# A change to a kernel

A Trainium2 kernel in Tile for eight cores. Each change is traced through the code before it is run; then its result is given, and at the end why.

## The inputs

From the reference program:

~~~python
D_MODEL = 1024
BATCH = 1
SEQ = 256
DEPTH = 2
N_MIXERS = 3
D_HEAD = 64
ROT_DIM = D_HEAD // 4
ROPE_THETA = 500000.0
D_FF = 2816
PLE_DIM = 256
RMS_EPS = 1e-6
NEG_INF = -1e30
N_NORMS = 8
A_PAIRS = ((128, 1), (512, 4), (2048, 16))
A_HEADS = 8
A_BLOCK = 64
B_HEADS = 16
B_KV_HEADS = 4
B_RADIUS = 128
B_BLOCK = 128
C_HEADS = 16
GRID_W = 64
NA_ROWS = 8
NA_COLS = 16
NA_QC = 16
NA_KC = 2 * NA_QC
kernel_name = "hybrid_dilated_swa_natten_macaron"
_drawn_inputs = setup_float32
def setup_float32(seed: int = 0) -> dict:
    key = jax.random.key(0)
    ks = jax.random.split(key, 16)
    f32 = jnp.float32
    def dense(k, shape, fan_in):
        return jax.random.normal(k, shape, f32) * (fan_in ** -0.5)
    n_a = len(range(0, DEPTH, N_MIXERS))
    n_b = len(range(1, DEPTH, N_MIXERS))
    n_c = len(range(2, DEPTH, N_MIXERS))
    ng = len(A_PAIRS)
    return {
        "x": jax.random.normal(ks[0], (BATCH, SEQ, D_MODEL), f32),
        "p": jax.random.normal(ks[1], (DEPTH, BATCH, SEQ, PLE_DIM), f32),
        "norm_g": 1.0 + 0.02 * jax.random.normal(ks[2], (DEPTH, N_NORMS, D_MODEL), f32),
        "ffn_wi": dense(ks[3], (DEPTH, 2, D_MODEL, 2 * D_FF), D_MODEL),
        "ffn_wo": dense(ks[4], (DEPTH, 2, D_FF, D_MODEL), D_FF),
        "ple_proj": dense(ks[5], (DEPTH, PLE_DIM, D_MODEL), PLE_DIM),
        "ple_gate": dense(ks[6], (DEPTH, D_MODEL, D_MODEL), D_MODEL),
        "a_wqkv": dense(ks[7], (n_a, D_MODEL, 3 * ng * A_HEADS * D_HEAD), D_MODEL),
        "a_wo": dense(ks[8], (n_a, A_HEADS * D_HEAD, D_MODEL), A_HEADS * D_HEAD),
        "b_wqkv": dense(ks[9], (n_b, D_MODEL, (B_HEADS + 2 * B_KV_HEADS) * D_HEAD), D_MODEL),
        "b_wo": dense(ks[10], (n_b, B_HEADS * D_HEAD, D_MODEL), B_HEADS * D_HEAD),
        "b_sink": 0.5 * jax.random.normal(ks[11], (n_b, B_HEADS), f32),
        "c_wqkv": dense(ks[12], (n_c, D_MODEL, 3 * C_HEADS * D_HEAD), D_MODEL),
        "c_wo": dense(ks[13], (n_c, C_HEADS * D_HEAD, D_MODEL), C_HEADS * D_HEAD),
        "c_rpb": 0.1 * jax.random.normal(ks[14], (n_c, C_HEADS, 2 * NA_ROWS - 1, 2 * NA_COLS - 1), f32),
    }
def setup_float32(seed=0):
    import zlib
    import numpy as np
    out = dict(_drawn_inputs(seed))
    spreads = {}
    factors = {'b_sink': 8.0}
    for name, (base, spread) in spreads.items():
        noise = np.random.default_rng([zlib.crc32(name.encode()), seed]).standard_normal(out[name].shape)
        drawn = base * np.exp(spread * noise) if base else spread * noise
        out[name] = __import__('jax').numpy.asarray(drawn.astype(out[name].dtype))
    for name, factor in factors.items():
        out[name] = (out[name] * factor).astype(out[name].dtype)
    return out
def setup_inputs():
    return {k: jnp.asarray(v).astype(jnp.bfloat16) for k, v in setup_float32(0).items()}
~~~

## The kernel

This version passes the check below. Lines that stand in the diff are not repeated here, as marked.

~~~python
import numpy as np
import concourse.bass as bass
from concourse import mybir
BF = mybir.dt.bfloat16
F32 = mybir.dt.float32
ACT = mybir.ActivationFunctionType
ALU = mybir.AluOpType
AX = mybir.AxisListType
D = 1024
FFC = 352
EPS = 1e-6
NEG = -1e30
FT = ((0, 128), (128, 128), (256, 96))
def input_shard_spec():
    return {}
def _positions():
    t = np.zeros((2, 128), np.int64)
    for h in range(2):
        for r in range(8):
            for i in range(16):
                t[h, r * 16 + i] = 16 * i + 2 * r + h
    return t
def _consts():
    import ml_dtypes
    pos = _positions()
    inv = 500000.0 ** (-np.arange(0, 16, 2, dtype=np.float32) / 16)
    rope = np.zeros((128, 2, 2, 16), np.float32)
    for h in range(2):
        ang = pos[h].astype(np.float32)[:, None] * inv[None, :].astype(np.float32)
        c, s = np.cos(ang), np.sin(ang)
        rope[:, h, 0, 0:8] = c
        rope[:, h, 0, 8:16] = c
        rope[:, h, 1, 0:8] = -s
        rope[:, h, 1, 8:16] = s
    ma = np.zeros((128, 2, 512), np.float32)
    mb = np.zeros((128, 2, 512), np.float32)
    for h in range(2):
        q = pos[h][:, None]
        for kt in range(2):
            k = pos[kt][None, :]
            ma[:, h, kt * 128:(kt + 1) * 128] = np.where(np.abs(q - k) <= 64, 0, NEG)
            vb = np.where(np.abs(q - k) <= 128, 0, NEG)
            mb[:, h, kt * 128:(kt + 1) * 128] = vb
            mb[:, h, 256 + kt * 128:256 + (kt + 1) * 128] = vb
        k = pos[h][None, :]
        ma[:, h, 256:384] = np.where((q % 4) == (k % 4), 0, NEG)
        ma[:, h, 384:512] = np.where((q % 16) == (k % 16), 0, NEG)
    cst = np.concatenate(
        [np.eye(128, dtype=np.float32), ma.reshape(128, -1), mb.reshape(128, -1)], axis=1
    ).astype(ml_dtypes.bfloat16)
    return cst, rope.reshape(128, 64)
def kernel(tc, ins, outs):
    nc = tc.nc
    out = outs[0]
    cst_np, rope_np = _consts()
    cst_d = nc.inline_tensor(cst_np, name="cstb")
# ... lines 57 to 80 stand in the diff
        nc.scalar.dma_start(out=cst[:, 0:128], in_=cst_d[:, 0:128])
        gn = ap.tile([16, D], BF, name="gn")
        nc.scalar.dma_start(out=gn[:], in_=ins["norm_g"].rearrange("l n d -> (l n) d"))
        xo = [ap.tile([16, D], BF, name=f"xo{h}") for h in range(2)]
        xr = ins["x"][0].rearrange("(i r) d -> r i d", i=16)
        wi = [[None, None], [None, None]]
        wo = [[None, None], [None, None]]
# ... lines 88 to 98 stand in the diff
        for h in range(2):
# ... lines 100 to 159 stand in the diff
            nc.scalar.activation(ss[:], ss[:], ACT.Ln, scale=1.0 / D, bias=EPS)
# ... lines 161 to 166 stand in the diff
            for d in range(8):
                src = p2[:, d * 128:(d + 1) * 128].rearrange("p (r i) -> p r i", r=8)
                if d % 2:
# ... lines 170 to 178 stand in the diff
            r = sp.tile([128, 16], F32, name="rstd")
# ... lines 180 to 203 stand in the diff
                s = sems.pop(0)
                inc = cc.remote_dma_broadcast_einops(
                    dst[:].rearrange("p r d i -> p r (d i)"), src[:].rearrange("p d i -> p (d i)"),
                    remote_sem=s, repeat="R p f -> S p R f")
                cc.wait_inc(s, inc, acquire=[dst[:]])
            def alltoall(dst, src):
                s = sems.pop(0)
                inc = cc.remote_dma_broadcast_einops(dst, src, remote_sem=s, rearrange="R p S f -> S p R f")
                cc.wait_inc(s, inc, acquire=[dst])
            def ffn(h, l, f, hn, k):
                w1, w2 = wi[l][f], wo[l][f]
                hd = []
                for j, (o, n) in enumerate(FT):
                    p_ = ps()
# ... lines 218 to 236 stand in the diff
                    pv = p_[:].rearrange("p (d t) -> p d t", d=4)
                    for dd in range(4):
                        d = b * 4 + dd
                        for j, (o, n) in enumerate(FT):
                            nc.tensor.matmul(pv[:, dd, :], w2[0:n, j, d * 128:(d + 1) * 128], hd[j][0:n],
                                             start=(j == 0), stop=(j == 2))
                    for q in range(2):
                        dst = snd[:, :, b * 4 + q * 2:b * 4 + q * 2 + 2, :].rearrange("p s d i -> p d s i")
                        src = pv[:, q * 2:q * 2 + 2, :].rearrange("p d (s i) -> p d s i", s=8)
                        if q:
# ... lines 247 to 396 stand in the diff
                    nc.tensor.transpose(tp[:, k * 16:(k + 1) * 16], po[l][h][:, k * 128:(k + 1) * 128], ident[0:16, 0:16])
                pT = sp.tile([128, 2, 16], BF, name="pT")
                nc.vector.tensor_copy(pT[:].rearrange("p a b -> p (a b)"), tp[:, 0:32])
                e = ps()
# ... lines 401 to 460 stand in the diff
                    nc.tensor.transpose(p_[:, d * 128:(d + 1) * 128], hr[:, d, :], ident)
                ob = ap.tile([128, D], BF, name=f"ob{h}", tag=f"xt{h}")
                nc.vector.tensor_copy(ob[:, 0:512], p_[:, 0:512])
# ... lines 464 to 466 stand in the diff
~~~

## The check

Each version is built for the chip and then run in the instruction-level simulator with its race detector on. The run must end, and the outputs must be finite and agree with the reference within bounds. A version can fail by a data race, a semaphore race, a deadlock, NaN or inf, wrong values, a read of memory that it has not written, or a refusal by the build. The simulator fills memory that was never written with NaN and refuses most reads of bytes that still belong to an earlier tile. Tile gives a tile its slot at its first write; tiles of one tag take their slots in the order in which the code first writes them, while other ready work may be reordered; a deadlock over slots is found when the kernel is built.

## Change 1, to the kernel above

~~~diff
--- before.py
+++ after.py
@@ -57,24 +57,31 @@
     rope_d = nc.inline_tensor(rope_np, name="ropef")
     pid = nc.sync.partition_id()
     off = pid * 2
+    ET = mybir.EngineType
     with (
         tc.sbuf_pool(name="w", bufs=1) as wp,
         tc.sbuf_pool(name="a", bufs=1) as ap,
         tc.sbuf_pool(name="s", bufs=3) as sp,
         tc.psum_pool(name="p", bufs=8) as pp,
     ):
+        gate_on = [None]
         def ld(t, src):
-            return nc.sync.dma_start(out=t, in_=src)
+            i = nc.sync.dma_start(out=t, in_=src)
+            if gate_on[0] is not None:
+                tc.add_manual_dep(i.ins, gate_on[0].ins.name,
+                                  mybir.DependencyInfo(mybir.DependencyClass.Sync, mybir.DependencyReason.DATA),
+                                  reason="spread the weight loads")
+            return i
         def ps(dtype=F32):
             n = 512 if dtype == F32 else 1024
             return pp.tile([128, n], dtype, name="ps", tag="ps")
+        nc.scalar.preload_act_table_set("natural_log_exp_and_others")
         cst = wp.tile([128, 128 + 2048], BF, name="cst")
         ident = cst[:, 0:128]
         rope = wp.tile([128, 2, 2, 16], F32, name="rope")
         ones = wp.tile([128, 128], BF, name="ones")
         nc.vector.memset(ones[:], 1.0 / D)
         xt = [ap.tile([128, D], BF, name=f"xt{h}") for h in range(2)]
-        nc.scalar.preload_act_table_set("natural_log_exp_and_others")
         x4 = ins["x"][0].rearrange("(i r h) d -> h r i d", i=16, r=8, h=2)
         for h in range(2):
             nc.scalar.dma_start(out=xt[h][:], in_=x4[h])
@@ -88,11 +95,12 @@
         def load_wi(l, f):
             j = (2 * l + f) % 3
             wi[l][f] = wp.tile([128, 8, 2 * FFC], BF, name=f"wi{l}{f}", tag=f"wi{j}")
-            wo[l][f] = wp.tile([128, 3, D], BF, name=f"wo{l}{f}", tag=f"wo{j}")
             src = ins["ffn_wi"][l, f].rearrange("(k p) (g c) -> p k g c", p=128, g=2)
             for g in range(2):
                 ld(wi[l][f][:, :, g * FFC:(g + 1) * FFC], src[:, :, g, bass.ds(pid * FFC, FFC)])
         def load_wo(l, f):
+            j = (2 * l + f) % 3
+            wo[l][f] = wp.tile([128, 3, D], BF, name=f"wo{l}{f}", tag=f"wo{j}")
             for j, (o, n) in enumerate(FT):
                 ld(wo[l][f][0:n, j, :], ins["ffn_wo"][l, f, bass.ds(pid * FFC + o, n), :])
         load_wi(0, 0)
@@ -100,60 +108,88 @@
             ld(xo[h][:], xr[bass.ds(off + h, 1)].rearrange("o i d -> (o i) d"))
         load_wo(0, 0)
         ld(rope[:].rearrange("p a b c -> p (a b c)"), rope_d[:, :])
-        aqkv = wp.tile([128, 8, 576], BF, name="aqkv")
+        aqkv = wp.tile([128, 8, 576], BF, name="aqkv", tag="aqkv")
         aw = ins["a_wqkv"][0].rearrange("(k p) (j c) -> p k j c", p=128, c=512)
-        for j in range(9):
-            ld(aqkv[:, :, j * 64:(j + 1) * 64], aw[:, :, j, bass.ds(pid * 64, 64)])
-        ld(cst[:, 128:], cst_d[:, 128:])
-        awo = wp.tile([64, 8, D], BF, name="awo")
-        ld(awo[:], ins["a_wo"][0].rearrange("(r p) d -> p r d", p=64))
-        load_wi(0, 1)
-        load_wo(0, 1)
+        awo = wp.tile([128, 4, D], BF, name="awo", tag="awo")
+        bw_ = {}
         po = [[ap.tile([16, 256], BF, name=f"po{l}{h}") for h in range(2)] for l in range(2)]
         pr = ins["p"].rearrange("l o (i r) c -> l r (o i) c", i=16)
-        for l in range(2):
+        snk = ap.tile([128, 2], BF, name="snk")
+        pg = [None, None]
+        pj = [None, None]
+        def load_aqkv(j0, j1):
+            for j in range(j0, j1):
+                ld(aqkv[:, :, j * 64:(j + 1) * 64], aw[:, :, j, bass.ds(pid * 64, 64)])
+        def load_misc():
+            ld(cst[:, 128:], cst_d[:, 128:])
+            ld(snk[:], ins["b_sink"][:, bass.ds(pid * 2, 2)].partition_broadcast(128).rearrange("p o c -> p (o c)"))
+        def load_awo():
+            ld(awo[:], ins["a_wo"][0].rearrange("(r p) d -> p r d", p=128))
+        def load_po(l):
             for h in range(2):
                 ld(po[l][h][:], pr[l, bass.ds(off + h, 1)].rearrange("o i d -> (o i) d"))
-        pg = [None, None]
-        pj = [None, None]
-        def load_ple(l):
-            pg[l] = wp.tile([128, 8, D], BF, name=f"pg{l}", tag="pg")
             pj[l] = wp.tile([128, 2, D], BF, name=f"pj{l}", tag="pj")
             ld(pj[l][:], ins["ple_proj"][l].rearrange("(k p) d -> p k d", p=128))
-            ld(pg[l][:], ins["ple_gate"][l].rearrange("(k p) d -> p k d", p=128))
-        load_ple(0)
-        load_wi(1, 0)
-        load_wo(1, 0)
-        snk = ap.tile([128, 2], BF, name="snk")
-        ld(snk[:], ins["b_sink"][:, bass.ds(pid * 2, 2)].partition_broadcast(128).rearrange("p o c -> p (o c)"))
-        def load_b():
+        def load_pg(l, q):
+            if q == 0:
+                pg[l] = wp.tile([128, 8, D], BF, name=f"pg{l}", tag="pg")
+            src = ins["ple_gate"][l].rearrange("(k p) d -> p k d", p=128)
+            ld(pg[l][:, q * 4:q * 4 + 4, :], src[:, q * 4:q * 4 + 4, :])
+        def load_bqkv():
             bqkv = wp.tile([128, 8, 256], BF, name="bqkv", tag="aqkv")
             bw = ins["b_wqkv"][0].rearrange("(k p) c -> p k c", p=128)
             ld(bqkv[:, :, 0:128], bw[:, :, bass.ds(pid * 128, 128)])
             ld(bqkv[:, :, 128:192], bw[:, :, bass.ds((pid // 2) * 64 + 1024, 64)])
             ld(bqkv[:, :, 192:256], bw[:, :, bass.ds((pid // 2) * 64 + 1280, 64)])
-            bwo = wp.tile([128, 8, D], BF, name="bwo", tag="awo")
-            ld(bwo[:], ins["b_wo"][0].rearrange("(r p) d -> p r d", p=128))
-            return bqkv, bwo
+            bw_["qkv"] = bqkv
+        def load_bwo(q):
+            if q == 0:
+                bw_["wo"] = wp.tile([128, 8, D], BF, name="bwo")
+            ld(bw_["wo"][:, q * 4:q * 4 + 4, :], ins["b_wo"][0].rearrange("(r p) d -> p r d", p=128)[:, q * 4:q * 4 + 4, :])
+        LOADS = {
+            ("f0", 0, 0, 0): [lambda: load_aqkv(0, 9)],
+            ("f0", 0, 0, 1): [load_misc, load_awo],
+            ("m1", 0, 0): [lambda: load_wi(0, 1)],
+            ("m1", 0, 1): [lambda: load_wo(0, 1), lambda: load_po(0)],
+            ("v", 0, 0): [lambda: load_pg(0, 0)],
+            ("f0", 0, 1, 0): [lambda: load_pg(0, 1)],
+            ("f2", 0, 1, 0): [lambda: load_wi(1, 0)],
+            ("f0", 0, 1, 1): [lambda: load_wo(1, 0)],
+            ("q", 0, 1): [load_bqkv],
+            ("f0", 1, 0, 0): [lambda: load_bwo(0)],
+            ("f0", 1, 0, 1): [lambda: load_bwo(1), lambda: load_wi(1, 1)],
+            ("m1", 1, 0): [lambda: load_wo(1, 1), lambda: load_po(1)],
+            ("v", 1, 0): [lambda: load_pg(1, 0)],
+            ("f0", 1, 1, 0): [lambda: load_pg(1, 1)],
+        }
+        def gate(key, inst):
+            fs = LOADS.pop(key, None)
+            if fs:
+                gate_on[0] = inst
+                for f in fs:
+                    f()
+                gate_on[0] = None
         qpad = [ap.tile([128, 4, 128], BF, name=f"qpad{h}") for h in range(2)]
         for h in range(2):
             nc.gpsimd.memset(qpad[h][:], 0.0)
-        gps = ps(BF)
-        for d in range(8):
-            nc.tensor.transpose(gps[:, d * 16:(d + 1) * 16], gn[:, d * 128:(d + 1) * 128], ident[0:16, 0:16])
         gT = ap.tile([128, 8, 16], F32, name="gT")
-        nc.vector.tensor_copy(gT[:].rearrange("p a b -> p (a b)"), gps[:, 0:128])
-        for j in (1, 5, 9, 13):
-            nc.vector.tensor_scalar(gT[:, :, j], gT[:, :, j], 0.5, None, ALU.mult)
         def G(l, n, w=16):
             return gT[:, :, l * 8 + n].unsqueeze(2).to_broadcast([128, 8, w])
         hT = [ap.tile([128, 8, 16], F32, name=f"hT{h}") for h in range(2)]
         hn0 = [ap.tile([128, 8, 8, 16], BF, name=f"hn0{h}") for h in range(2)]
-        for h in range(2):
-            p_ = ps(BF)
+        NS = 2 * (5 + 1 + 6)
+        ag_t = {(k, h): ap.tile([128, 8, 8, 16], BF, name=f"ag{k}{h}") for k in range(6) for h in range(2)}
+        aa_t = {(k, h): ap.tile([128, 8, 8, 16], BF, name=f"aa{k}{h}") for k in range(4) for h in range(2)}
+        ao_t = {(k, h): ap.tile([128, 8, 16], BF, name=f"ao{k}{h}") for k in range(2) for h in range(2)}
+        shared = [t[:] for t in (*ag_t.values(), *aa_t.values(), *ao_t.values())]
+        def setup_g():
+            gps = ps(BF)
             for d in range(8):
-                nc.tensor.transpose(p_[:, d * 16:(d + 1) * 16], xo[h][:, d * 128:(d + 1) * 128], ident[0:16, 0:16])
-            nc.vector.tensor_copy(hT[h][:].rearrange("p a b -> p (a b)"), p_[:, 0:128])
+                nc.tensor.transpose(gps[:, d * 16:(d + 1) * 16], gn[:, d * 128:(d + 1) * 128], ident[0:16, 0:16])
+            nc.vector.tensor_copy(gT[:].rearrange("p a b -> p (a b)"), gps[:, 0:128])
+            for j in (1, 5, 9, 13):
+                nc.vector.tensor_scalar(gT[:, :, j], gT[:, :, j], 0.5, None, ALU.mult)
+        def setup_x(h):
             sq = sp.tile([128, D], BF, name="sqx", tag="snd")
             ss = sp.tile([128, 1], F32, name="ssx")
             nc.scalar.activation(sq[:], xt[h][:], ACT.Square, accum_out=ss[:])
@@ -161,6 +197,8 @@
             nc.scalar.activation(ss[:], ss[:], ACT.Exp, scale=-0.5)
             xn = sp.tile([128, D], BF, name="xn", tag="snd")
             nc.vector.tensor_scalar(xn[:], xt[h][:], ss[:], None, ALU.mult)
+            return xn
+        def setup_hn(h, xn):
             p2 = ps(BF)
             for d in range(8):
                 nc.tensor.transpose(p2[:, d * 128:(d + 1) * 128], xn[:, d * 128:(d + 1) * 128], ident)
@@ -170,9 +208,12 @@
                     nc.vector.tensor_scalar(hn0[h][:, :, d, :], src, gT[:, d, 0:1], None, ALU.mult)
                 else:
                     nc.scalar.activation(hn0[h][:, :, d, :], src, ACT.Copy, scale=gT[:, d, 0:1])
-        def rstd(src):
-            sq = sp.tile([128, 8, 16], BF, name="sq")
-            nc.scalar.activation(sq[:], src, ACT.Square)
+        def setup_h(h):
+            p_ = ps(BF)
+            for d in range(8):
+                nc.tensor.transpose(p_[:, d * 16:(d + 1) * 16], xo[h][:, d * 128:(d + 1) * 128], ident[0:16, 0:16])
+            nc.vector.tensor_copy(hT[h][:].rearrange("p a b -> p (a b)"), p_[:, 0:128])
+        def rstd(sq):
             p_ = ps()
             for d in range(8):
                 nc.tensor.matmul(p_[:, 0:16], ones[:], sq[:, d, :], start=(d == 0), stop=(d == 7))
@@ -180,24 +221,24 @@
             nc.scalar.activation(r[:], p_[:, 0:16], ACT.Ln, bias=EPS)
             nc.scalar.activation(r[:], r[:], ACT.Exp, scale=-0.5)
             return r[:].unsqueeze(1).to_broadcast([128, 8, 16])
-        def residual(h, y, l, n):
+        def square(src):
+            sq = sp.tile([128, 8, 16], BF, name="sq")
+            nc.scalar.activation(sq[:], src, ACT.Square)
+            return sq
+        def gain(y, g):
             yg = sp.tile([128, 8, 16], F32, name="yg")
-            nc.vector.tensor_tensor(yg[:], y, G(l, n), ALU.mult)
-            r = rstd(y)
-            nc.vector.tensor_tensor(yg[:], yg[:], r, ALU.mult)
-            nc.vector.tensor_tensor(hT[h][:], hT[h][:], yg[:], ALU.add)
-        def prenorm(h, l, n):
-            hg = sp.tile([128, 8, 16], F32, name="hg")
-            nc.vector.tensor_tensor(hg[:], hT[h][:], G(l, n), ALU.mult)
-            r = rstd(hT[h][:])
-            hn = sp.tile([128, 8, 16], BF, name="hn")
-            nc.vector.tensor_tensor(hn[:], hg[:], r, ALU.mult)
-            return hn
-        NS = 2 * (5 + 1 + 6)
-        ag_t = {(k, h): ap.tile([128, 8, 8, 16], BF, name=f"ag{k}{h}") for k in range(6) for h in range(2)}
-        aa_t = {(k, h): ap.tile([128, 8, 8, 16], BF, name=f"aa{k}{h}") for k in range(4) for h in range(2)}
-        ao_t = {(k, h): ap.tile([64 * (k + 1), 8, 16], BF, name=f"ao{k}{h}") for k in range(2) for h in range(2)}
-        shared = [t[:] for t in (*ag_t.values(), *aa_t.values(), *ao_t.values())]
+            nc.vector.tensor_tensor(yg[:], y, g, ALU.mult)
+            return yg
+        def sigmoid_den(u):
+            nc.vector.tensor_scalar(u, u, 1e19, 1.0, ALU.min, ALU.add)
+            nc.scalar.activation(u, u, ACT.Ln)
+            nc.scalar.activation(u, u, ACT.Exp, scale=-1.0)
+        kA = ap.tile([128, 2, 128], BF, name="kA")
+        kB = ap.tile([128, 2, 128], BF, name="kB")
+        vA = [ap.tile([128, 3, 2, 64], BF, name=f"vA{h}") for h in range(2)]
+        vB = [ap.tile([128, 64], BF, name=f"vB{h}") for h in range(2)]
+        sk = ap.tile([128, 2], F32, name="sk")
+        nsk = ap.tile([128, 2], F32, name="nsk")
         with tc.collective(replica_groups=[list(range(8))], shared_outs=shared, sems=NS) as cc:
             sems = list(cc.sems)
             def allgather(dst, src):
@@ -218,19 +259,22 @@
                     pv = p_[:, 0:256].rearrange("p (g t) -> p g t", g=2)
                     for g in range(2):
                         for d in range(8):
-                            nc.tensor.matmul(
+                            mm = nc.tensor.matmul(
                                 pv[0:n, g, :].rearrange("p (r i) -> p r i", r=8),
                                 w1[:, d, g * FFC + o:g * FFC + o + n], hn[:, :, d, :],
                                 start=(d == 0), stop=(d == 7))
+                            if g == 0 and d == 0:
+                                gate((f"f{j}", l, f, h), mm)
                     u = sp.tile([128, 128], F32, name="u")
                     nc.scalar.activation(u[0:n], pv[0:n, 0, :], ACT.Exp, scale=-1.0)
                     gs = sp.tile([128, 128], F32, name="gs")
-                    nc.vector.tensor_scalar(u[0:n], u[0:n], 1.0, None, ALU.add)
-                    nc.vector.reciprocal(u[0:n], u[0:n])
+                    sigmoid_den(u[0:n])
                     nc.vector.tensor_tensor(gs[0:n], u[0:n], pv[0:n, 0, :], ALU.mult)
                     t = sp.tile([128, 128], BF, name="hd", tag=f"hd{j}")
                     nc.vector.tensor_tensor(t[0:n], gs[0:n], pv[0:n, 1, :], ALU.mult)
                     hd.append(t)
+                    yield
+                w2 = wo[l][f]
                 snd = sp.tile([128, 8, 8, 16], BF, name="snd")
                 for b in range(2):
                     p_ = ps()
@@ -247,150 +291,179 @@
                             nc.scalar.activation(dst, src, ACT.Copy)
                         else:
                             nc.vector.tensor_copy(dst, src)
+                    if b == 0:
+                        yield
                 rcv = aa_t[k, h]
                 alltoall(rcv[:].rearrange("p r d i -> p r (d i)"), snd[:].rearrange("p r d i -> p r (d i)"))
+                yield
                 p_ = ps()
                 for r in range(8):
                     nc.tensor.matmul(p_[:, 0:128], ident, rcv[:, r, :, :].rearrange("p d i -> p (d i)"),
                                      start=(r == 0), stop=(r == 7))
                 return p_[:, 0:128].rearrange("p (d i) -> p d i", d=8)
+            def norms(h, y, l, n, res):
+                sq = square(y)
+                yg = gain(y, G(l, n))
+                yield
+                r = rstd(sq)
+                nc.vector.tensor_tensor(yg[:], yg[:], r, ALU.mult)
+                nc.vector.tensor_tensor(hT[h][:], hT[h][:], yg[:], ALU.add)
+                if l == 1 and n == 7:
+                    return
+                sq = square(hT[h][:])
+                n2 = (l * 8 + n + 1)
+                hg = gain(hT[h][:], G(n2 // 8, n2 % 8))
+                yield
+                r = rstd(sq)
+                hn = sp.tile([128, 8, 16], BF, name="hn")
+                nc.vector.tensor_tensor(hn[:], hg[:], r, ALU.mult)
+                res.append(hn)
             def rope_units(h, src, dst, n):
                 cb = rope[:, h, 0, :].unsqueeze(1).to_broadcast([128, n, 16])
                 sb = rope[:, h, 1, :].unsqueeze(1).to_broadcast([128, n, 16])
                 t1 = sp.tile([128, 6, 16], F32, name="t1")
                 t2 = sp.tile([128, 6, 16], F32, name="t2")
+                nc.scalar.activation(dst[:, :, 16:64], src[:, :, 16:64], ACT.Copy)
                 nc.vector.tensor_tensor(t1[:, 0:n, :], src[:, :, 0:16], cb, ALU.mult)
                 nc.vector.tensor_tensor(t2[:, 0:n, 0:8], src[:, :, 8:16], sb[:, :, 0:8], ALU.mult)
                 nc.vector.tensor_tensor(t2[:, 0:n, 8:16], src[:, :, 0:8], sb[:, :, 8:16], ALU.mult)
                 nc.vector.tensor_tensor(dst[:, :, 0:16], t1[:, 0:n, :], t2[:, 0:n, :], ALU.add)
-                nc.scalar.activation(dst[:, :, 16:64], src[:, :, 16:64], ACT.Copy)
-            def softmax_T(sps, nh, sink=None):
-                w = 512 // nh
-                mx = sp.tile([128, 2], F32, name="mx")
-                nm = sp.tile([128, 2], F32, name="nm")
-                den = sp.tile([128, 2], F32, name="den")
-                nc.vector.tensor_reduce(mx[:, 0:nh], sps[:].rearrange("p (g k) -> p g k", g=nh), AX.X, ALU.max)
-                nc.vector.tensor_scalar(nm[:, 0:nh], mx[:, 0:nh], -0.125, None, ALU.mult)
-                if sink is not None:
-                    nc.vector.tensor_tensor(nm[:], nm[:], sink[1][:], ALU.min)
-                P = sp.tile([128, 512], BF, name="P")
-                for g in range(nh):
-                    nc.scalar.activation(P[:, g * w:(g + 1) * w], sps[:, g * w:(g + 1) * w], ACT.Exp,
-                                         scale=0.125, bias=nm[:, g:g + 1], accum_out=den[:, g:g + 1])
-                if sink is not None:
-                    es = sp.tile([128, 2], F32, name="es")
-                    nc.vector.tensor_tensor(es[:], nm[:], sink[0][:], ALU.add)
-                    nc.scalar.activation(es[:], es[:], ACT.Exp)
-                    nc.vector.tensor_tensor(den[:], den[:], es[:], ALU.add)
-                nc.vector.reciprocal(den[:, 0:nh], den[:, 0:nh])
-                for g in range(nh):
-                    nc.vector.tensor_scalar(P[:, g * w:(g + 1) * w], P[:, g * w:(g + 1) * w], den[:, g:g + 1], None, ALU.mult)
-                tp = ps(BF)
-                for k in range(4):
-                    nc.tensor.transpose(tp[:, k * 128:(k + 1) * 128], P[:, k * 128:(k + 1) * 128], ident)
-                PT = sp.tile([128, 4, 128], BF, name="PT")
-                pf = PT[:].rearrange("p a b -> p (a b)")
-                nc.vector.tensor_copy(pf[:, 0:256], tp[:, 0:256])
-                nc.scalar.activation(pf[:, 256:512], tp[:, 256:512], ACT.Copy)
-                return PT
             def regroup(hn):
                 t = sp.tile([128, 8, 128], BF, name="hr", tag="hr", bufs=2)
                 for q in range(2):
                     nc.vector.tensor_copy(t[:, q * 4:q * 4 + 4, :].rearrange("p d (r i) -> p d r i", r=8),
                                           hn[:, :, q * 4:q * 4 + 4, :].rearrange("p r d i -> p d r i"))
                 return t
-            def mixer_a(hns):
-                k01 = ap.tile([128, 2, 128], BF, name="k01")
-                vt = [None] * 2
-                for h in range(2):
-                    hn = regroup(hns[h])
-                    pq, pv = ps(), ps()
-                    for d in range(8):
-                        nc.tensor.matmul(pq[:, 0:384], hn[:, d, :], aqkv[:, d, 0:384], start=(d == 0), stop=(d == 7))
-                    for d in range(8):
-                        nc.tensor.matmul(pv[:, 0:192], hn[:, d, :], aqkv[:, d, 384:576], start=(d == 0), stop=(d == 7))
-                    qk = sp.tile([128, 6, 64], BF, name="qk")
-                    rope_units(h, pq[:, 0:384].rearrange("p (u c) -> p u c", u=6), qk[:], 6)
-                    vt[h] = ap.tile([128, 3, 64], BF, name=f"va{h}")
-                    nc.vector.tensor_copy(vt[h][:].rearrange("p a b -> p (a b)"), pv[:, 0:192])
-                    tp = ps(BF)
-                    qf = qk[:].rearrange("p a b -> p (a b)")
-                    nc.tensor.transpose(tp[:, 0:128], qf[:, 0:128], ident)
-                    nc.tensor.transpose(tp[:, 128:256], qf[:, 192:320], ident)
-                    nc.tensor.transpose(tp[0:64, 256:384], qf[:, 128:192], ident)
-                    nc.tensor.transpose(tp[0:64, 384:512], qf[:, 320:384], ident)
-                    nc.vector.tensor_copy(qpad[h][0:64, 0, :], tp[0:64, 0:128])
-                    nc.scalar.activation(k01[:, h, :], tp[:, 128:256], ACT.Copy)
-                    nc.vector.tensor_copy(qpad[h][64:128, 1, :], tp[64:128, 0:128])
-                    nc.vector.tensor_copy(qpad[h][0:64, 2:4, :].rearrange("p a b -> p (a b)"), tp[0:64, 256:512])
-                ys = []
-                for h in range(2):
-                    s = ps()
-                    nc.tensor.matmul(s[:], ident, cst[:, 128 + 512 * h:128 + 512 * (h + 1)], start=True, stop=False, skip_group_check=True)
-                    nc.tensor.matmul(s[:, 0:256], qpad[h][:, 0, :], k01[:].rearrange("p a b -> p (a b)"), start=False, stop=False, skip_group_check=True)
-                    nc.tensor.matmul(s[:, 256:384], qpad[h][:, 1, :], k01[:, h, :], start=False, stop=False, skip_group_check=True)
-                    nc.tensor.matmul(s[:, 384:512], qpad[h][:, 2, :], qpad[h][:, 3, :], start=False, stop=True, skip_group_check=True)
-                    PT = softmax_T(s, 1)
-                    o = ps()
-                    vs = (vt[0][:, 0, :], vt[1][:, 0, :], vt[h][:, 1, :], vt[h][:, 2, :])
-                    for k in range(4):
-                        nc.tensor.matmul(o[0:64, 0:128], vs[k], PT[:, k, :], start=(k == 0), stop=(k == 3))
-                    so = sp.tile([64, 128], BF, name="soa")
-                    nc.vector.tensor_copy(so[:], o[0:64, 0:128])
-                    rc = ao_t[0, h]
-                    alltoall(rc[:], so[:].rearrange("p (s i) -> p s i", s=8))
-                    ys.append(out_proj(rc, awo))
-                return ys
-            def out_proj(rc, w):
+            def softmax(s, nh, sink, P, di):
+                w = 512 // nh
+                nm = sp.tile([128, 2], F32, name="nm")
+                den = sp.tile([128, 2], F32, name="den")
+                nc.vector.tensor_reduce(nm[:, 0:nh], s[:].rearrange("p (g k) -> p g k", g=nh), AX.X, ALU.max, negate=True)
+                if sink:
+                    nc.vector.tensor_tensor(nm[:], nm[:], nsk[:], ALU.min)
+                for g in range(nh):
+                    nc.scalar.activation(P[:, g * w:(g + 1) * w], s[:, g * w:(g + 1) * w], ACT.Exp,
+                                         bias=nm[:, g:g + 1], accum_out=den[:, g:g + 1])
+                if sink:
+                    es = sp.tile([128, 2], F32, name="es")
+                    nc.vector.tensor_tensor(es[:], nm[:], sk[:], ALU.add)
+                    nc.scalar.activation(es[:], es[:], ACT.Exp)
+                    nc.vector.tensor_tensor(den[:], den[:], es[:], ALU.add)
+                nc.vector.reciprocal(den[:, 0:nh], den[:, 0:nh])
+                for g in range(nh):
+                    nc.vector.tensor_scalar(di[:, g, :], ident, den[:, g:g + 1], None, ALU.mult)
+            def transpose_p(P, di, nh):
+                tp = ps()
+                for k in range(4):
+                    nc.tensor.matmul(tp[:, k * 128:(k + 1) * 128], P[:, k * 128:(k + 1) * 128], di[:, k * nh // 4, :], start=True, stop=True)
+                PT = sp.tile([128, 4, 128], BF, name="PT")
+                pf = PT[:].rearrange("p a b -> p (a b)")
+                nc.vector.tensor_copy(pf[:, 0:256], tp[:, 0:256])
+                nc.scalar.activation(pf[:, 256:512], tp[:, 256:512], ACT.Copy)
+                return PT
+            def mixer_a(h, hnr):
+                hn = regroup(hnr)
+                pq, pv = ps(), ps()
+                for d in range(8):
+                    mm = nc.tensor.matmul(pq[:, 0:384], hn[:, d, :], aqkv[:, d, 0:384], start=(d == 0), stop=(d == 7))
+                    if d == 0:
+                        gate(("m1", 0, h), mm)
+                for d in range(8):
+                    nc.tensor.matmul(pv[:, 0:192], hn[:, d, :], aqkv[:, d, 384:576], start=(d == 0), stop=(d == 7))
+                qk = sp.tile([128, 6, 64], BF, name="qk")
+                rope_units(h, pq[:, 0:384].rearrange("p (u c) -> p u c", u=6), qk[:], 6)
+                pvv = pv[:, 0:192].rearrange("p (a b) -> p a b", a=3)
+                nc.vector.tensor_copy(vA[h][:], pvv.unsqueeze(2).to_broadcast([128, 3, 2, 64]))
+                yield
+                tp = ps(BF)
+                qf = qk[:].rearrange("p a b -> p (a b)")
+                nc.tensor.transpose(tp[:, 0:128], qf[:, 0:128], ident)
+                nc.tensor.transpose(tp[:, 128:256], qf[:, 192:320], ident)
+                nc.tensor.transpose(tp[0:64, 256:384], qf[:, 128:192], ident)
+                nc.tensor.transpose(tp[0:64, 384:512], qf[:, 320:384], ident)
+                nc.scalar.activation(kA[:, h, :], tp[:, 128:256], ACT.Copy)
+                nc.vector.tensor_scalar(qpad[h][0:64, 0, :], tp[0:64, 0:128], 0.125, None, ALU.mult)
+                nc.vector.tensor_scalar(qpad[h][64:128, 1, :], tp[64:128, 0:128], 0.125, None, ALU.mult)
+                nc.vector.tensor_scalar(qpad[h][0:64, 2, :], tp[0:64, 256:384], 0.125, None, ALU.mult)
+                nc.scalar.activation(qpad[h][0:64, 3, :], tp[0:64, 384:512], ACT.Copy)
+                yield
+                s = ps()
+                nc.tensor.matmul(s[:], ident, cst[:, 128 + 512 * h:128 + 512 * (h + 1)], start=True, stop=False, skip_group_check=True)
+                nc.tensor.matmul(s[:, 256:384], qpad[h][:, 1, :], kA[:, h, :], start=False, stop=False, skip_group_check=True)
+                nc.tensor.matmul(s[:, 384:512], qpad[h][:, 2, :], qpad[h][:, 3, :], start=False, stop=False, skip_group_check=True)
+                nc.tensor.matmul(s[:, 0:256], qpad[h][:, 0, :], kA[:].rearrange("p a b -> p (a b)"), start=False, stop=True, skip_group_check=True)
+                P = sp.tile([128, 512], BF, name="P")
+                di = sp.tile([128, 2, 128], BF, name="di")
+                softmax(s, 1, False, P, di)
+                yield
+                PT = transpose_p(P, di, 1)
+                yield
+                o = ps()
+                vs = (vA[0][:, 0], vA[1][:, 0], vA[h][:, 1], vA[h][:, 2])
+                for k in range(4):
+                    mm = nc.tensor.matmul(o[:, 0:128], vs[k].rearrange("p a b -> p (a b)"), PT[:, k, :], start=(k == 0), stop=(k == 3))
+                gate(("v", 0, h), mm)
+                so = sp.tile([128, 128], BF, name="so")
+                nc.vector.tensor_copy(so[:], o[:, 0:128])
+                rc = ao_t[0, h]
+                alltoall(rc[:], so[:].rearrange("p (s i) -> p s i", s=8))
+                yield
+                oc = sp.tile([128, 4, 16], BF, name="oc")
+                rv = rc[:].rearrange("p (j e) i -> p j e i", e=2)
+                nc.vector.tensor_copy(oc[0:64], rv[0:64, :, 0, :])
+                nc.scalar.activation(oc[64:128], rv[64:128, :, 1, :], ACT.Copy)
+                return out_proj(oc, awo, 4)
+            def out_proj(rc, w, n):
                 y = ps()
                 yv = y[:, 0:128].rearrange("p (d i) -> p d i", d=8)
                 for d in range(8):
-                    for r in range(8):
-                        nc.tensor.matmul(yv[:, d, :], w[:, r, d * 128:(d + 1) * 128], rc[:, r, :], start=(r == 0), stop=(r == 7))
+                    for r in range(n):
+                        nc.tensor.matmul(yv[:, d, :], w[:, r, d * 128:(d + 1) * 128], rc[:, r, :], start=(r == 0), stop=(r == n - 1))
                 return yv
-            def mixer_b(hns):
-                bqkv, bwo = bw_[0]
-                kT = ap.tile([128, 2, 128], BF, name="kTb")
-                vt = [None] * 2
-                for h in range(2):
-                    hn = regroup(hns[h])
-                    pq = ps()
-                    for d in range(8):
-                        nc.tensor.matmul(pq[:, 0:256], hn[:, d, :], bqkv[:, d, :], start=(d == 0), stop=(d == 7))
-                    qk = sp.tile([128, 4, 64], BF, name="qkb")
-                    rope_units(h, pq[:, 0:192].rearrange("p (u c) -> p u c", u=3), qk[:, 0:3, :], 3)
-                    nc.vector.tensor_copy(qk[:, 3, :], qk[:, 2, :])
-                    vt[h] = ap.tile([128, 64], BF, name=f"vb{h}")
-                    nc.vector.tensor_copy(vt[h][:], pq[:, 192:256])
-                    tp = ps(BF)
-                    qf = qk[:].rearrange("p a b -> p (a b)")
-                    nc.tensor.transpose(tp[:, 0:128], qf[:, 0:128], ident)
-                    nc.tensor.transpose(tp[:, 128:256], qf[:, 128:256], ident)
-                    nc.vector.tensor_copy(qpad[h][0:64, 0, :], tp[0:64, 0:128])
-                    nc.vector.tensor_copy(qpad[h][64:128, 1, :], tp[64:128, 0:128])
-                    nc.scalar.activation(kT[:, h, :], tp[:, 128:256], ACT.Copy)
-                sk = ap.tile([128, 2], F32, name="sk")
-                nsk = ap.tile([128, 2], F32, name="nsk")
-                nc.vector.tensor_copy(sk[:], snk[:])
-                nc.vector.tensor_scalar(nsk[:], snk[:], -1.0, None, ALU.mult)
-                ys = []
-                for h in range(2):
-                    s = ps()
-                    nc.tensor.matmul(s[:], ident, cst[:, 1152 + 512 * h:1152 + 512 * (h + 1)], start=True, stop=False, skip_group_check=True)
-                    for j in range(2):
-                        nc.tensor.matmul(s[:, j * 256:(j + 1) * 256], qpad[h][:, j, :],
-                                         kT[:].rearrange("p a b -> p (a b)"), start=False, stop=(j == 1), skip_group_check=True)
-                    PT = softmax_T(s, 2, (sk, nsk))
-                    so = sp.tile([128, 128], BF, name="sob")
-                    o = ps()
-                    for j in range(2):
-                        for k in range(2):
-                            nc.tensor.matmul(o[j * 64:(j + 1) * 64, 0:128], vt[k][:], PT[:, j * 2 + k, :], start=(k == 0), stop=(k == 1))
-                    nc.vector.tensor_copy(so[:], o[:, 0:128])
-                    rc = ao_t[1, h]
-                    alltoall(rc[:], so[:].rearrange("p (s i) -> p s i", s=8))
-                    ys.append(out_proj(rc, bwo))
-                return ys
+            def mixer_b(h, hnr):
+                bqkv = bw_["qkv"]
+                hn = regroup(hnr)
+                pq = ps()
+                for d in range(8):
+                    mm = nc.tensor.matmul(pq[:, 0:256], hn[:, d, :], bqkv[:, d, :], start=(d == 0), stop=(d == 7))
+                    if d == 0:
+                        gate(("m1", 1, h), mm)
+                qk = sp.tile([128, 4, 64], BF, name="qkb")
+                rope_units(h, pq[:, 0:192].rearrange("p (u c) -> p u c", u=3), qk[:, 0:3, :], 3)
+                nc.vector.tensor_copy(qk[:, 3, :], qk[:, 2, :])
+                nc.vector.tensor_copy(vB[h][:], pq[:, 192:256])
+                yield
+                tp = ps(BF)
+                qf = qk[:].rearrange("p a b -> p (a b)")
+                nc.tensor.transpose(tp[:, 0:128], qf[:, 0:128], ident)
+                nc.tensor.transpose(tp[:, 128:256], qf[:, 128:256], ident)
+                nc.scalar.activation(kB[:, h, :], tp[:, 128:256], ACT.Copy)
+                nc.vector.tensor_scalar(qpad[h][0:64, 0, :], tp[0:64, 0:128], 0.125, None, ALU.mult)
+                nc.vector.tensor_scalar(qpad[h][64:128, 1, :], tp[64:128, 0:128], 0.125, None, ALU.mult)
+                yield
+                s = ps()
+                nc.tensor.matmul(s[:], ident, cst[:, 1152 + 512 * h:1152 + 512 * (h + 1)], start=True, stop=False, skip_group_check=True)
+                for j in range(2):
+                    nc.tensor.matmul(s[:, j * 256:(j + 1) * 256], qpad[h][:, j, :],
+                                     kB[:].rearrange("p a b -> p (a b)"), start=False, stop=(j == 1), skip_group_check=True)
+                P = sp.tile([128, 512], BF, name="P")
+                di = sp.tile([128, 2, 128], BF, name="di")
+                softmax(s, 2, True, P, di)
+                yield
+                PT = transpose_p(P, di, 2)
+                yield
+                o = ps()
+                for j in range(2):
+                    for k in range(2):
+                        mm = nc.tensor.matmul(o[j * 64:(j + 1) * 64, 0:128], vB[k][:], PT[:, j * 2 + k, :], start=(k == 0), stop=(k == 1))
+                gate(("v", 1, h), mm)
+                so = sp.tile([128, 128], BF, name="so")
+                nc.vector.tensor_copy(so[:], o[:, 0:128])
+                rc = ao_t[1, h]
+                alltoall(rc[:], so[:].rearrange("p (s i) -> p s i", s=8))
+                yield
+                return out_proj(rc, bw_["wo"], 8)
+            eT = {}
             def ple_e(l, h):
                 tp = ps(BF)
                 for k in range(2):
@@ -401,60 +474,52 @@
                 for d in range(8):
                     for k in range(2):
                         nc.tensor.matmul(e[:, d * 16:(d + 1) * 16], pj[l][:, k, d * 128:(d + 1) * 128], pT[:, k, :], start=(k == 0), stop=(k == 1))
-                eT = ap.tile([128, 8, 16], F32, name=f"eT{l}{h}")
-                nc.vector.tensor_copy(eT[:].rearrange("p a b -> p (a b)"), e[:, 0:128])
-                return eT
-            def ple(h, l, eT):
-                hn = prenorm(h, l, 6)
+                eT[l, h] = ap.tile([128, 8, 16], F32, name=f"eT{l}{h}")
+                nc.vector.tensor_copy(eT[l, h][:].rearrange("p a b -> p (a b)"), e[:, 0:128])
+            def ple(h, l, hn):
                 z = ps()
                 for d in range(8):
                     for k in range(8):
-                        nc.tensor.matmul(z[:, d * 16:(d + 1) * 16], pg[l][:, k, d * 128:(d + 1) * 128], hn[:, k, :], start=(k == 0), stop=(k == 7))
+                        mm = nc.tensor.matmul(z[:, d * 16:(d + 1) * 16], pg[l][:, k, d * 128:(d + 1) * 128], hn[:, k, :], start=(k == 0), stop=(k == 7))
+                        if d == 0 and k == 0:
+                            gate(("q", l, h), mm)
                 u = sp.tile([128, 8, 16], F32, name="uz")
                 uf = u[:].rearrange("p a b -> p (a b)")
                 nc.scalar.activation(uf, z[:, 0:128], ACT.Exp, scale=-1.0)
-                nc.vector.tensor_scalar(uf, uf, 1.0, None, ALU.add)
-                nc.vector.reciprocal(uf, uf)
-                nc.vector.tensor_tensor(u[:], u[:], eT[:], ALU.mult)
-                residual(h, u[:], l, 7)
-            ak = 0
-            bw_ = []
-            cur = hn0
-            for l in range(2):
-                if l:
-                    for h in range(2):
-                        allgather(ag_t[ak, h], prenorm(h, l, 0))
-                    cur = [ag_t[ak, h] for h in range(2)]
+                sigmoid_den(uf)
+                nc.vector.tensor_tensor(u[:], u[:], eT[l, h][:], ALU.mult)
+                return u[:]
+            def half(h):
+                res = []
+                cur = hn0[h]
+                ak = 0
+                for l in range(2):
+                    y = yield from ffn(h, l, 0, cur, l * 2)
+                    yield from norms(h, y, l, 1, res)
+                    cur = ag_t[ak, h]
+                    allgather(cur, res.pop())
                     ak += 1
-                ys = [ffn(h, l, 0, cur[h], l * 2) for h in range(2)]
-                for h in range(2):
-                    residual(h, ys[h], l, 1)
-                    allgather(ag_t[ak, h], prenorm(h, l, 2))
-                cur = [ag_t[ak, h] for h in range(2)]
-                ak += 1
-                if l == 0:
-                    load_wi(1, 1)
-                    load_wo(1, 1)
-                ys = (mixer_a if l == 0 else mixer_b)(cur)
-                for h in range(2):
-                    residual(h, ys[h], l, 3)
-                    allgather(ag_t[ak, h], prenorm(h, l, 4))
-                cur = [ag_t[ak, h] for h in range(2)]
-                ak += 1
-                if l == 0:
-                    bw_.append(load_b())
-                es = [ple_e(l, h) for h in range(2)]
-                ys = [ffn(h, l, 1, cur[h], l * 2 + 1) for h in range(2)]
-                for h in range(2):
-                    residual(h, ys[h], l, 5)
-                    ple(h, l, es[h])
-                if l == 0:
-                    load_ple(1)
-            o5 = out[0].rearrange("(i r h) d -> h r i d", i=16, r=8, h=2)
-            for h in range(2):
+                    yield
+                    y = yield from (mixer_a if l == 0 else mixer_b)(h, cur)
+                    yield from norms(h, y, l, 3, res)
+                    cur = ag_t[ak, h]
+                    allgather(cur, res.pop())
+                    ak += 1
+                    yield
+                    y = yield from ffn(h, l, 1, cur, l * 2 + 1)
+                    yield from norms(h, y, l, 5, res)
+                    yield
+                    y = ple(h, l, res.pop())
+                    yield from norms(h, y, l, 7, res)
+                    if l == 0:
+                        cur = ag_t[ak, h]
+                        allgather(cur, res.pop())
+                        ak += 1
+                    yield
                 hb = sp.tile([128, 8, 16], BF, name="hn")
                 nc.vector.tensor_copy(hb[:], hT[h][:])
                 allgather(ag_t[ak, h], hb)
+                yield
                 hr = regroup(ag_t[ak, h])
                 p_ = ps(BF)
                 for d in range(8):
@@ -464,3 +529,35 @@
                 nc.scalar.activation(ob[:, 512:1024], p_[:, 512:1024], ACT.Copy)
                 nc.sync.dma_start(out=o5[h, 0:4], in_=ob[0:64, :])
                 nc.scalar.dma_start(out=o5[h, 4:8], in_=ob[64:128, :])
+                yield
+            o5 = out[0].rearrange("(i r h) d -> h r i d", i=16, r=8, h=2)
+            gens = {"a": half(0), "b": half(1)}
+            def run(names):
+                for t in names.split():
+                    who = t[0]
+                    if t[1:] == "ee0" or t[1:] == "ee1":
+                        ple_e(int(t[-1]), "ab".index(who))
+                        continue
+                    next(gens[who])
+            FFN = "af0 af1 af2 ag0 ag1 bf0 bf1 as bf2 an1 bg0 an2 bg1"
+            MIX = "am1 am2 bs bn1 bn2 bm1 bm2 ac bc ap bp av bv ao bo an1 bn1 an2 bn2"
+            with tc.manual_schedule(engines={ET.PE, ET.Activation, ET.DVE, ET.Pool}):
+                setup_g()
+                xn = [setup_x(h) for h in range(2)]
+                for h in range(2):
+                    setup_hn(h, xn[h])
+                for h in range(2):
+                    setup_h(h)
+                run(FFN)
+                nc.vector.tensor_copy(sk[:], snk[:])
+                nc.vector.tensor_scalar(nsk[:], snk[:], -1.0, None, ALU.mult)
+                run(MIX)
+                run("aee0 bee0")
+                run(FFN)
+                run("aq bs an1 bn1 an2 bn2 bq")
+                run("af0 af1 bn1 af2 bn2 ag0 ag1 bf0 bf1 as bf2 an1 bg0 an2 bg1")
+                run(MIX)
+                run("aee1 bee1")
+                run(FFN)
+                run("aq bs an1 bn1 bn2 bq az bn1 bz")
+                run("ax bx")
~~~

### Trace

1. The hunks in order.
 - Setup: `ld` gains a manual dependency on `gate_on[0]`, and the activation table preload moves up.
 - `load_wo` now creates the `wo` tile itself.
 - Weight loads move into the `LOADS` table. `awo` becomes `[128, 4, D]`, and `bwo` becomes `[128, 8, D]` without tag `awo`.
 - Setup splits into `setup_g/x/hn/h`. The k=0 `ao` tiles grow to 128 partitions. `kA`, `kB`, `vA`, `vB`, `sk`, `nsk` come from pool `a`.
 - The reciprocal becomes `sigmoid_den`. `ffn`, the norms and the mixers become generators. Softmax normalises through `di`.
 - The driver `run` steps both halves under `manual_schedule`.

2. Does the token count match the yields? `ffn` yields after f0, f1, f2, g0 and g1. Then come s and n1 in `norms`, and n2 after the allgather. `FFN` has 8 tokens for a and 5 for b. `MIX` gives a: m1 m2 c p v o n1 n2. It gives b: s n1 n2 followed by the same eight. For l=0 the tail gives a q n1 n2 and b s n1 n2 q, with b's n1 n2 inside the next FFN string. For l=1, `norms` with n == 7 returns early, so a takes q n1 z x and b takes s n1 n2 q n1 z x. Every token lands on its segment.

3. Does half a read half b's keys too early? `ac` reads `kA[:]` whole, and `bm2` writes `kA[:, 1, :]` earlier in `MIX`. `av` reads `vA[1]`, written in `bm1`. The same order serves `kB` and `vB`. Tile sees these writes before the reads, so the accesses are ordered.

4. Semaphores: `NS` = 24. Each half uses 6 allgathers (ag 0, 1, 2, 3, 4, 5) and 6 alltoalls (4 ffn, 2 mixer). Two halves pop 24, each used once and in the same order on every core. Each receive tile is filled once.

5. Are the gated loads written before their readers?
 - `load_aqkv` fires at f0 of (0,0,0), before `am1`. `load_misc` and `load_awo` fire at `bf0`, before the `sk` copy and `ao`.
 - `load_wi(0,1)` fires at `am1`; `load_wo(0,1)` and `load_po(0)` at `bm1`, before `aee0`. Both halves of `pg[0]` arrive by f0 of (0,1,0), before `aq`.
 - `load_wi(1,0)` fires at `af2` and `load_wo(1,0)` at `bf0` of (0,1); `load_bqkv` at `bq`.
 - `load_bwo(0)` and `load_bwo(1)` plus `load_wi(1,1)` fire in layer 1's first ffn; `wo(1,1)` at `am1`. `pg[1]` is split over `av` and the next `af0`.
 Each gate matmul precedes its DMA and does not read that DMA's bytes, so no cycle arises. `wi0` for (1,1) replaces (0,0), whose readers are finished.

6. Slots in `s` with 3 buffers: setup first-writes sq0, xn0, sq1, xn1 under tag `snd`. The fourth takes sq0's slot, whose Square is done. `yg` has at most one live tile per half plus the one being written. PSUM tiles are consumed inside their segments, well under 8. No slot deadlock shows.

7. The mathematics. `tensor_reduce(... negate=True)` gives −max of already scaled scores, since q is multiplied by 0.125. `transpose_p` forms P.T times diag(1/den); index `k * nh // 4` is 0,0,0,0 for nh=1 and 0,0,1,1 for nh=2, all written. The four `start=True` matmuls use disjoint columns; `first_mm` clears bits and not data, as the Trainium skill's PSUM page states, so the earlier columns stay.

8. The paired `oc`: `(j e)` gives r = 2j+e. Partitions 0–63 take even r and 64–127 odd r, so row j·128+p equals r·64+channel, matching `awo` in `(r p)` with p=128. `vA` duplicates v so both halves exist. In `sigmoid_den`, `u` is cut to 1e19 before Ln. Finite.

9. Does the new separate `bwo` fit? Pool `w`, bytes per partition: cst 4352, rope 256, ones 256, wi 3×11264 = 33792, wo 3×6144 = 18432, aqkv 9216, awo 8192, pg 16384, pj 4096, bwo 16384. Sum 111360.

10. Pool `a`: xt 4096, gn 2048, xo 4096, po 2048, snk 32, qpad 2048, gT 512, hT 1024, hn0 4096, ag 12×2048 = 24576, aa 8×2048 = 16384, ao 1024, kA and kB 1024, vA 1536, vB 256, sk and nsk 64, eT 2048. Sum 66912. `ob` shares the `xt` tags.

11. Pool `s`, one buffer each: snd 2048, ssx 32, rstd 64, sq 256, yg 512, hn 256, u 512, gs 512, hd0–2 768, t1 384, t2 384, nm, den and es 96, PT 1024, qk 768, P 1024, di 512, so 256, oc 128, qkb 512, pT 64, uz 512. Sum 10624, times 3 is 31872. `hr` with 2 buffers adds 4096, giving 35968.

12. Total: 111360 + 66912 + 35968 = 214240 bytes. The Trainium skill's SBUF page gives 224 KiB active less 16 KiB descriptor scratch, 212992 bytes. The total is 1248 over. The same sum for the earlier code: `w` 103168 (awo and bwo share 16384), `a` 66144, `s` 3×10784 + 4096 = 36448; together 205760, which fits. The 8192 net growth in `w` crosses the line. None of the tags named drops out.

13. Weighing: schedule, semaphores, loads and mathematics close. The space total does not, by a narrow margin that rests on the scratch being the full 16 KiB. If it is, allocation fails at the build, ahead of any run. The forecast is a build refusal for SBUF space. Should it fit, the riskiest access is `kA` across halves, closed by `bm2` standing before `ac`.

Verdict before the run: the build refuses it (chance of passing: 40 in 100).

### Result

The version was refused by the build.

~~~text
ValueError: Not enough space for pool "s" with 35.125 kb per partition, max_allocated=0 in MemoryType.SB. There was 33.75 kb per partition left
Pool allocated at kernel.py:74
~~~

## Trying a fix

Steps 11 and 12 found it: 35.125 kb is step 11's 35968 bytes for pool "s", against 33.75 kb, or 34560. The repair needs 1408 bytes; `qkb` sharing `qk`'s slots saves 3×512 = 1536, leaving weight prefetch and separate `bwo` intact.

~~~diff
--- before.py
+++ after.py
@@ -429,5 +429,5 @@
                     if d == 0:
                         gate(("m1", 1, h), mm)
-                qk = sp.tile([128, 4, 64], BF, name="qkb")
+                qk = sp.tile([128, 4, 64], BF, name="qkb", tag="qk")
                 rope_units(h, pq[:, 0:192].rearrange("p (u c) -> p u c", u=3), qk[:, 0:3, :], 3)
                 nc.vector.tensor_copy(qk[:, 3, :], qk[:, 2, :])
~~~

Pool "s" falls to 34432 bytes, 33.625 kb, 128 bytes under the room named. The shared slot is 768 bytes. In `MIX` each half's `m2` reads `qk` before the other half's `m1` writes one, and the layers follow each other, so three slots suffice without a deadlock. The remaining risk is a fault in the new manual schedule that the refusal hid; the tile lifetimes and token counts read as consistent. Chance of passing: 77 in 100.

The patched version passed the check.

The run confirms that the new pool sizes fit and that no hidden fault fails the check; the patched version was not run on a chip. The patch cures the fault and gives up no overlap, as `qk` is dead before `qkb` is written. "each half's `m2` reads `qk` before the other half's `m1` writes one" holds within `MIX` only for half a; `bm2` follows `am1`. The three slots still suffice, since `am2` reads its `qk` before `bm1` writes one. Giving `uz` the tag of `u` would free as much.

## Why change 1 failed

The deciding rule is the build's capacity check: each tag takes its largest tile times its `bufs`, and pool `s` is placed after `w` and `a`. Before the change `bwo` and `awo` lay under one tag, so one slot served both layers' output weights. Halving `awo` while giving `bwo` its own slot raised pool `w` by 8192 bytes.

On a chip. The build refuses this version, so no program exists and nothing reaches a chip.

The trace in hindsight. Steps 9 to 12 decided it: their pool sums recount correctly.

Step 12 takes the room to be 212992 bytes, so its "1248 over" is too small: the message implies 212832, and the overrun is 1408. Nothing printed shows where the other 160 bytes go. The step's figure of 205760 for the earlier code stands and fits under the 212832 that the message implies.

On the doubt of step 13, whether the full scratch is reserved, the space left agrees with a reservation of the full 16 KiB, apart from those 160 bytes.

To carry over. When a change gives a tile a tag of its own, adds or enlarges a tile, or raises `bufs`, add up every SBUF pool open at the same time in bytes, each tag once at its largest tile times its `bufs`, and compare the sum with the room. The pool that the message names need not be the one that grew.
